# A change to a kernel

A Trainium2 kernel in Tile. Each change is traced through the code before it is run; then its result is given, and at the end why.

## The inputs

From the reference program:

~~~python
D_MODEL = 2048
BATCH = 1
SEQ = 256
DEPTH = 2
HEAD_DIM = 128
MIX_WIDTH = D_MODEL
GDN_HEADS = MIX_WIDTH // (2 * HEAD_DIM)
GDN_WIDTH = GDN_HEADS * HEAD_DIM
LRU_WIDTH = MIX_WIDTH - GDN_WIDTH
LRU_BLOCK = HEAD_DIM
LRU_BLOCKS = LRU_WIDTH // LRU_BLOCK
FOX_HEADS = MIX_WIDTH // (2 * HEAD_DIM)
FOX_WIDTH = FOX_HEADS * HEAD_DIM
MOBA_HEADS = (MIX_WIDTH - FOX_WIDTH) // HEAD_DIM
MOBA_WIDTH = MOBA_HEADS * HEAD_DIM
CONV_WIDTH = 4
GDN_CHUNK = 64
LRU_C = 8.0
FOX_Q_BLOCK = 128
MOBA_BLOCK = 256
MOBA_TOPK = 3
MOBA_Q_CHUNK = 16
ROPE_THETA = 500000.0
ROPE_DIM = HEAD_DIM // 4
D_FF = ((8 * D_MODEL + 3 * 256 - 1) // (3 * 256)) * 256
NORM_EPS = 1e-6
N_EVEN = (DEPTH + 1) // 2
N_ODD = DEPTH // 2
AB_SIZES = (GDN_WIDTH, GDN_WIDTH, GDN_WIDTH, GDN_WIDTH, GDN_HEADS, GDN_HEADS, LRU_WIDTH, LRU_WIDTH)
AB_IN = 4 * GDN_WIDTH + 2 * GDN_HEADS + 2 * LRU_WIDTH
CD_SIZES = (FOX_WIDTH, FOX_WIDTH, FOX_WIDTH, FOX_HEADS, MOBA_WIDTH, MOBA_WIDTH, MOBA_WIDTH)
~~~

The reference program's inputs, by name, type and shape:

~~~text
x: float32 [1, 256, 2048]
ab_norm: float32 [1, 2048]
ab_w_in: float32 [1, 2048, 6160]
ab_conv_qkv: float32 [1, 4, 3072]
ab_a_log: float32 [1, 8]
ab_dt_bias: float32 [1, 8]
ab_out_norm: float32 [1, 128]
ab_lru_conv_w: float32 [1, 4, 1024]
ab_lru_conv_b: float32 [1, 1024]
ab_lru_wa: float32 [1, 8, 128, 128]
ab_lru_ba: float32 [1, 1024]
ab_lru_wx: float32 [1, 8, 128, 128]
ab_lru_bx: float32 [1, 1024]
ab_lru_lambda: float32 [1, 1024]
ab_w_out: float32 [1, 2048, 2048]
cd_norm: float32 [1, 2048]
cd_w_in: float32 [1, 2048, 6152]
cd_f_bias: float32 [1, 8]
cd_w_out: float32 [1, 2048, 2048]
ffn_norm: float32 [2, 2048]
ffn_w_gate: float32 [2, 2048, 5632]
ffn_w_up: float32 [2, 2048, 5632]
ffn_w_down: float32 [2, 5632, 2048]
final_norm: float32 [2048]
~~~

## The kernel

This version passes the check below. Parts that the changes do not touch are left out, as marked.

~~~python
import concourse.bass as bass
from concourse import mybir
from concourse.mybir import dt
F32, F32R, I32 = dt.float32, dt.float32r, dt.int32
AF = mybir.ActivationFunctionType
ALU = mybir.AluOpType
AX = mybir.AxisListType
PSUM = bass.MemoryType.PSUM
D = 2048
T = 256
NK = D // 128
NH = 8
FF = 5632
NJ = FF // 128
EPS = 1e-6
SCALE = 128 ** -0.5
_COLS = [("n0", 16), ("n1", 16), ("n2", 16), ("n3", 16), ("cq", 96), ("cl", 32), ("clb", 8),
         ("lba", 8), ("lbx", 8), ("lam", 8), ("on", 1), ("alog", 8), ("dtb", 8), ("fb", 8)]
COL, _o = {}, 0
for _n, _w in _COLS:
    COL[_n] = (_o, _o + _w)
    _o += _w
NCOL = _o
_TABS = [("ident", 128), ("ones", 128), ("vm", 128), ("u", 128), ("mz", 128), ("mneg", 128), ("md", 128),
         ("lm", 160), ("i32", 32), ("cos", 256), ("sin", 256)]
TAB, _o = {}, 0
for _n, _w in _TABS:
    TAB[_n] = (_o, _o + _w)
    _o += _w
NTAB = _o
def body(tc, A, out, dbg=None):
    nc = tc.nc
    PE, S, V, G = nc.tensor, nc.scalar, nc.vector, nc.gpsimd
# ... lines 34 to 36 left out
    pool = lambda name, bufs, **kw: es.enter_context(tc.tile_pool(name=name, bufs=bufs, **kw))
    cst = pool("cst", 1)
    res = pool("res", 1)
    ogp = pool("og", 3)
    wr = pool("wr", 3)
    wh = pool("wh", 2)
    wl = pool("wl", 2)
    mx = pool("mx", 1)
    acc = pool("acc", 4, space=PSUM)
    msp = pool("msp", 4, space=PSUM)
    def ms(shape, name):
        return msp.tile(shape, F32, tag="ms", name=name)
    h = res.tile([128, 2, D], F32, name="h")
    X = res.tile([128, NK, 2, T], F32R, name="X")
    tab = cst.tile([128, NTAB], F32, name="tab")
    col = cst.tile([128, NCOL], F32, name="col")
    for g in range(4):
        nc.sync.dma_start(h[:, :, g * 512:(g + 1) * 512], A["x"][:, :, g * 512:(g + 1) * 512])
        if g == 0:
            nc.sync.dma_start(tab, A["tab"])
            nc.sync.dma_start(col, A["col"])
    tb = {n: tab[:, a:b] for n, (a, b) in TAB.items()}
    cl = {n: col[:, a:b] for n, (a, b) in COL.items()}
    lm = tb["lm"].rearrange("p (l n) -> p l n", l=5)
    def rsqrt(y, x, tmp):
        V.tensor_scalar(out=tmp.bitcast(I32), in0=x.bitcast(I32), scalar1=1, scalar2=None, op0=ALU.logical_shift_right)
        V.tensor_scalar(out=y.bitcast(I32), in0=tmp.bitcast(I32), scalar1=-1, scalar2=0x5F3759DF,
                        op0=ALU.mult, op1=ALU.add)
        for _ in range(3):
            V.tensor_tensor(out=tmp, in0=y, in1=y, op=ALU.mult)
            V.scalar_tensor_tensor(out=tmp, in0=tmp, scalar=-0.5, in1=x, op0=ALU.mult, op1=ALU.mult)
            V.scalar_tensor_tensor(out=y, in0=tmp, scalar=1.5, in1=y, op0=ALU.add, op1=ALU.mult)
    def log1p_exp_negabs(y, x, n, name):
        u = mx.tile([128, n], F32, name=name + "_u", tag="sm", bufs=12)
        z = mx.tile([128, n], F32, name=name + "_z", tag="sm", bufs=12)
        z2 = mx.tile([128, n], F32, name=name + "_z2", tag="sm", bufs=12)
        V.scalar_tensor_tensor(out=u, in0=x, scalar=-1.0, in1=x, op0=ALU.mult, op1=ALU.min)
        S.activation(u, u, AF.Exp)
        V.tensor_scalar_add(z, u, 2.0)
        V.reciprocal(z, z)
        V.tensor_tensor(out=z, in0=z, in1=u, op=ALU.mult)
        V.tensor_tensor(out=z2, in0=z, in1=z, op=ALU.mult)
        V.tensor_scalar(out=y, in0=z2, scalar1=2.0 / 19, scalar2=2.0 / 17, op0=ALU.mult, op1=ALU.add)
        for c in (15, 13, 11, 9, 7, 5, 3, 1):
            V.tensor_tensor(out=y, in0=y, in1=z2, op=ALU.mult)
            V.tensor_scalar_add(y, y, 2.0 / c)
        V.tensor_tensor(out=y, in0=y, in1=z, op=ALU.mult)
    def unit(src):
        raw = wr.tile([128, 2048], F32, name="raw")
        nc.sync.dma_start(raw, src)
        hi = wh.tile([128, 2048], F32R, name="whi")
        lo = wl.tile([128, 2048], F32R, name="wlo")
        for i in range(2):
            s = slice(i * 1024, (i + 1) * 1024)
            S.copy(hi[:, s], raw[:, s])
            V.tensor_sub(lo[:, s], raw[:, s], hi[:, s].bitcast(F32))
        return hi, lo
    def wstat(src):
        hi, lo = unit(src)
        hi, lo = (t.rearrange("p (k n) -> p k n", n=128) for t in (hi, lo))
        P = acc.tile([128, T], F32, name="Pw", tag="acc")
        for k in range(NK):
            PE.matmul(P, hi[:, k], X[:, k, 0], start=k == 0, stop=False)
            PE.matmul(P, hi[:, k], X[:, k, 1], start=False, stop=False)
            PE.matmul(P, lo[:, k], X[:, k, 0], start=False, stop=k == NK - 1)
        return P
    def xstat(xk, srcs):
        Ps = [acc.tile([128, 512], F32, name=f"Px{t}", tag="acc") for t in range(2)]
# ... lines 105 to 117 left out
    ssp = res.tile([128, 2, 4], F32, name="ssp")
    nrm = {}
    def sumsq(g):
        for t in range(2):
            j = mx.tile([128, 512], F32, name="junk", tag="t2", bufs=4)
            S.activation(j, h[:, t, g * 512:(g + 1) * 512], AF.Square, accum_out=ssp[:, t, g:g + 1])
    def to_x(g, w):
        for kt in range(4 * g, 4 * g + 4):
            P = ms([128, T], "Pt")
            for t in range(2):
                PE.transpose(P[:, t * 128:(t + 1) * 128], h[:, t, kt * 128:(kt + 1) * 128], tb["ident"])
            S.activation(X[:, kt, 0], P, AF.Copy, scale=w[:, kt:kt + 1])
            V.scalar_tensor_tensor(out=X[:, kt, 1], in0=P, scalar=w[:, kt:kt + 1], in1=X[:, kt, 0].bitcast(F32),
                                   op0=ALU.mult, op1=ALU.subtract)
    def rstd(bc=True):
        x = mx.tile([128, 2], F32, name="rx", tag="sm", bufs=12)
        tmp = mx.tile([128, 2], F32, name="rt", tag="sm", bufs=12)
        rs = res.tile([128, 2], F32, name="rs", tag="rs", bufs=2)
        V.tensor_reduce(out=x, in_=ssp, axis=AX.X, op=ALU.add)
        V.tensor_scalar(out=x, in0=x, scalar1=1.0 / D, scalar2=EPS, op0=ALU.mult, op1=ALU.add)
        rsqrt(rs, x, tmp)
        nrm["rs"] = rs
        if not bc:
            return
        dg = mx.tile([128, 2, 128], F32, name="dg", tag="t1", bufs=7)
        P = ms([128, 2, 128], "Prb")
        for t in range(2):
            V.tensor_scalar_mul(dg[:, t], tb["ident"], rs[:, t:t + 1])
            PE.matmul(P[:, t], tb["ones"], dg[:, t], start=True, stop=True)
        rb = res.tile([128, T], F32, name="rb", tag="rb", bufs=2)
        S.copy(rb, P.rearrange("p a b -> p (a b)"))
        nrm["rb"] = rb
    def out_proj(xk, srcs4, then=None):
        for g in range(4):
            Ps = xstat(xk, srcs4(g))
            for t in range(2):
                hs = h[:, t, g * 512:(g + 1) * 512]
                V.tensor_tensor(out=hs, in0=Ps[t], in1=hs, op=ALU.add)
            if then:
                then(g)
    def norm_then(w):
        def f(g):
            sumsq(g)
            to_x(g, w)
        return f
    def ffn(L, then):
        gu, dn = A[f"gu{L}"], A[f"dn{L}"]
        j = 0
        for piece in (16, 16, 12):
            tiles = []
            for jj in range(piece):
                if jj % 8 == 0:
                    tiles.append(ogp.tile([128, 8, 2, T], F32R, name="gt", tag="og"))
                dst = tiles[-1][:, jj % 8]
                Pg = wstat(gu[2 * j])
                a = mx.tile([128, T], F32, name="fa", tag="t1", bufs=7)
                V.tensor_tensor(out=a, in0=Pg, in1=nrm["rb"], op=ALU.mult)
                S.activation(a, a, AF.Silu)
                Pu = wstat(gu[2 * j + 1])
                b = mx.tile([128, T], F32, name="fb", tag="t1", bufs=7)
                V.tensor_tensor(out=b, in0=Pu, in1=nrm["rb"], op=ALU.mult)
                G.tensor_tensor(out=b, in0=a, in1=b, op=ALU.mult)
                S.copy(dst[:, 0], b)
                V.tensor_sub(dst[:, 1], b, dst[:, 0].bitcast(F32))
                j += 1
            last = j == NJ
            j0 = (j - piece) // 4
            out_proj(lambda k: tiles[k // 8][:, k % 8], lambda g: [dn[g, j0 + u] for u in range(piece // 4)],
                     then if last else None)
    def small_proj(src, n):
        raw = mx.tile([128, NK, n], F32, name="sraw", tag="t1", bufs=7)
        nc.sync.dma_start(raw, src)
        hi = mx.tile([128, NK, n], F32R, name="shi", tag="t1", bufs=7)
        lo = mx.tile([128, NK, n], F32R, name="slo", tag="t1", bufs=7)
        S.copy(hi, raw)
        V.tensor_sub(lo, raw, hi.bitcast(F32))
        P = ms([128, 2, n], "Ps")
        for t in range(2):
            ts = slice(t * 128, (t + 1) * 128)
            for k in range(NK):
                PE.matmul(P[:, t], X[:, k, 0, ts], hi[:, k], start=k == 0, stop=False)
                PE.matmul(P[:, t], X[:, k, 0, ts], lo[:, k], start=False, stop=False)
                PE.matmul(P[:, t], X[:, k, 1, ts], hi[:, k], start=False, stop=k == NK - 1)
        o = mx.tile([128, 2, n], F32, name="so", tag="so", bufs=1)
        for t in range(2):
            V.tensor_scalar_mul(o[:, t], P[:, t], nrm["rs"][:, t:t + 1])
        return o
    def conv(P, w, bias=None, dst=None):
        xp = mx.tile([128, T + 3], F32, name="xp", tag="xp", bufs=3)
        G.memset(xp[:, 0:3], 0.0)
        V.tensor_tensor(out=xp[:, 3:], in0=P, in1=nrm["rb"], op=ALU.mult)
        c = dst if dst is not None else mx.tile([128, T], F32, name="cv", tag="t1", bufs=7)
        if bias is None:
            V.tensor_scalar_mul(c, xp[:, 0:T], w[:, 0:1])
        else:
            V.tensor_scalar(out=c, in0=xp[:, 0:T], scalar1=w[:, 0:1], scalar2=bias, op0=ALU.mult, op1=ALU.add)
        for i in range(1, 4):
            V.scalar_tensor_tensor(out=c, in0=xp[:, i:i + T], scalar=w[:, i:i + 1], in1=c, op0=ALU.mult, op1=ALU.add)
        return c
    def mixer0():
        W = A["w0w"]
        ba = small_proj(A["w0s"], 16)
        beta = mx.tile([128, 2, NH], F32, name="beta")
        gg = mx.tile([128, 2, NH], F32, name="gg")
        S.activation(beta, ba[:, :, 0:NH], AF.Sigmoid)
        ea = mx.tile([128, NH], F32, name="ea")
        S.activation(ea, cl["alog"], AF.Exp)
        xa = mx.tile([128, 2, NH], F32, name="xa", tag="sm", bufs=12)
        for t in range(2):
            V.tensor_tensor(out=xa[:, t], in0=ba[:, t, NH:], in1=cl["dtb"], op=ALU.add)
        xaf, ggf = (t.rearrange("p a b -> p (a b)") for t in (xa, gg))
        log1p_exp_negabs(ggf, xaf, 16, "sp")
        V.scalar_tensor_tensor(out=ggf, in0=xaf, scalar=0.0, in1=ggf, op0=ALU.max, op1=ALU.add)
        for t in range(2):
            V.scalar_tensor_tensor(out=gg[:, t], in0=gg[:, t], scalar=-1.0, in1=ea, op0=ALU.mult, op1=ALU.mult)
        Pc = ms([128, 2, 16], "Pcum")
        PE.matmul(Pc[:, 0], tb["u"], ggf, start=True, stop=True)
        PE.matmul(Pc[:, 1], tb["vm"], ggf, start=True, stop=True)
        eG = mx.tile([128, 2, 2, NH], F32, name="eG")
        S.activation(eG.rearrange("p a b c -> p a (b c)"), Pc, AF.Exp)
        c8 = mx.tile([128, 2, 8], F32, name="c8")
        nl = mx.tile([128, 8], F32, name="nl", tag="sm", bufs=12)
        V.tensor_scalar_mul(nl, cl["lam"], -1.0)
        log1p_exp_negabs(c8[:, 1], nl, 8, "sl")
        V.scalar_tensor_tensor(out=c8[:, 1], in0=nl, scalar=0.0, in1=c8[:, 1], op0=ALU.max, op1=ALU.add)
        V.tensor_scalar_mul(c8[:, 1], c8[:, 1], 8.0)
        V.tensor_scalar_mul(c8[:, 0], c8[:, 1], -1.0)
        Ol = ogp.tile([128, 8, 2, T], F32R, name="Ol", tag="og")
        sc1 = ogp.tile([128, 2, 8, T], F32, name="lsc", tag="og")
        hsq = ogp.tile([128, 2, 8, T], F32, name="lhs", tag="og")
        R, XI, HS = sc1[:, 0], sc1[:, 1], hsq[:, 0]
        for half in range(2):
            ns = range(4 * half, 4 * half + 4)
            for n in ns:
                lw = mx.tile([128, 2, 128], F32, name="lw", tag="t1", bufs=7)
                nc.sync.dma_start(lw, A["lruw"][n])
                P = wstat(W[n])
                xc = conv(P, cl["cl"][:, 4 * n:4 * n + 4], cl["clb"][:, n:n + 1])
                Pg = ms([128, 2, T], "Pgate")
                PE.matmul(Pg[:, 0], lw[:, 0], xc, start=True, stop=True)
                PE.matmul(Pg[:, 1], lw[:, 1], xc, start=True, stop=True)
                S.activation(R[:, n], Pg[:, 0], AF.Sigmoid, bias=cl["lba"][:, n:n + 1])
                S.activation(XI[:, n], Pg[:, 1], AF.Sigmoid, bias=cl["lbx"][:, n:n + 1])
                G.tensor_tensor(out=XI[:, n], in0=XI[:, n], in1=xc, op=ALU.mult)
            aas, ts = {}, {}
            for n in ns:
                a, t = hsq[:, 1, n % 4], hsq[:, 1, 4 + n % 4]
                S.activation(t, R[:, n], AF.Tanh, scale=c8[:, 1, n:n + 1])
                S.activation(a, R[:, n], AF.Exp, scale=c8[:, 0, n:n + 1])
                d = mx.tile([128, T], F32, name="ld", tag="t1", bufs=7)
                V.tensor_scalar_add(d, t, 1.0)
                V.reciprocal(d, d)
                V.scalar_tensor_tensor(out=t, in0=t, scalar=2.0, in1=d, op0=ALU.mult, op1=ALU.mult)
                aas[n], ts[n] = a, t
            for n in ns:
                t, a = ts[n], aas[n]
                S.activation(t, t, AF.Sqrt)
                G.tensor_tensor(out=t, in0=t, in1=XI[:, n], op=ALU.mult)
                V.tensor_tensor_scan(out=HS[:, n], data0=a, data1=t, initial=0.0, op0=ALU.mult, op1=ALU.add)
        for n in range(8):
            P = wstat(W[8 + n])
            u = mx.tile([128, T], F32, name="ly", tag="t1", bufs=7)
            V.tensor_tensor(out=u, in0=P, in1=nrm["rb"], op=ALU.mult)
            S.activation(u, u, AF.Gelu_apprx_tanh)
            G.tensor_tensor(out=u, in0=u, in1=HS[:, n], op=ALU.mult)
            S.copy(Ol[:, n, 0], u)
            V.tensor_sub(Ol[:, n, 1], u, Ol[:, n, 0].bitcast(F32))
        Od = None
        heads = {}
        def head_proj(hd):
            qk = mx.tile([128, 2, 2, 128], F32, name="qk", tag="qk", bufs=5)
            vt = mx.tile([128, 2, 128], F32, name="vt", tag="vt", bufs=5)
            kt = mx.tile([128, 128], F32, name="kt", tag="kt", bufs=5)
            w = lambda i: cl["cq"][:, 4 * (8 * i + hd):4 * (8 * i + hd) + 4]
            for which, wi in ((0, 1), (1, 0)):
                P = wstat(W[16 + 3 * hd + which])
                c = conv(P, w(wi))
                S.activation(qk[:, :, which], c.rearrange("p (a b) -> p a b", a=2), AF.Silu)
            P = wstat(W[16 + 3 * hd + 2])
            c = conv(P, w(2))
            S.activation(c, c, AF.Silu)
            Pv = ms([128, 3, 128], "Pvt")
            for ch in range(2):
                PE.transpose(Pv[:, ch], c[:, ch * 128:(ch + 1) * 128], tb["ident"])
            PE.transpose(Pv[:, 2], qk[:, 0, 0], tb["ident"])
            S.copy(vt, Pv[:, 0:2])
            S.copy(kt, Pv[:, 2])
            sq = mx.tile([128, 2, 2, 128], F32, name="sq", tag="t2", bufs=4)
            S.activation(sq, qk, AF.Square)
            Pss = ms([128, 2, 2], "Pss")
            for ch in range(2):
                for which in range(2):
                    PE.matmul(Pss[:, which, ch:ch + 1], sq[:, ch, which], tb["ones"][:, 0:1], start=True, stop=True)
            x = mx.tile([128, 2, 2], F32, name="ssx", tag="sm", bufs=12)
            tmp = mx.tile([128, 2, 2], F32, name="sst", tag="sm", bufs=12)
            r = mx.tile([128, 2, 2], F32, name="ssr", tag="ssr", bufs=6)
            V.tensor_scalar_add(x, Pss, EPS)
            rsqrt(r, x, tmp)
            cc = mx.tile([128, 7, 2], F32, name="cc", tag="cc", bufs=6)
            bt = beta[:, :, hd]
# ... lines 318 to 325 left out
        def group(gr, Od, zsil):
            hds = range(4 * gr, 4 * gr + 4)
            sc = ogp.tile([128, 4, 8, 128], F32, name="gsc", tag="og")
            C, At, Cd, Px = (sc[:, i] for i in range(4))
            G.memset(Px, 0.0)
            for hh, hd in enumerate(hds):
                qk, vt, kt, cc = heads[hd]
                vg = mx.tile([128, 2, 128], F32, name="vg", tag="t1", bufs=7)
                Pd = ms([128, 2, 128], "Pd")
                for ch in range(2):
                    G.tensor_scalar_mul(vg[:, ch], tb["vm"], gg[:, ch, hd:hd + 1])
                    PE.matmul(Pd[:, ch], vg[:, ch], tb["u"], start=True, stop=True)
                dec = mx.tile([128, 2, 128], F32, name="dec", tag="t1", bufs=7)
                S.activation(dec, Pd, AF.Exp)
                G.tensor_tensor(out=dec, in0=dec, in1=tb["u"].unsqueeze(1).to_broadcast([128, 2, 128]), op=ALU.mult)
                Pk = ms([128, 2, 2, 128], "Pkk")
                for ch in range(2):
                    PE.matmul(Pk[:, ch].rearrange("p a b -> p (a b)"), qk[:, ch, 0],
                              qk[:, ch].rearrange("p a b -> p (a b)"), start=True, stop=True)
                for ch in range(2):
                    m = 4 * ch + hh
                    V.scalar_tensor_tensor(out=C[:, m], in0=Pk[:, ch, 0], scalar=cc[:, 3, ch:ch + 1], in1=dec[:, ch],
                                           op0=ALU.mult, op1=ALU.mult)
                    V.scalar_tensor_tensor(out=At[:, m], in0=Pk[:, ch, 1], scalar=cc[:, 0, ch:ch + 1], in1=dec[:, ch],
                                           op0=ALU.mult, op1=ALU.mult)
                    G.tensor_tensor(out=Cd[:, m], in0=C[:, m], in1=tb["md"], op=ALU.mult)
            Xi = mx.tile([128, 8, 32], F32, name="Xi", tag="xi", bufs=1)
            Vc = mx.tile([128, 8, 32], F32, name="Vc", tag="t1", bufs=7)
            def bc(t):
                return t.unsqueeze(1).to_broadcast([128, 8, 32])
            def to_px():
                for q in range(4):
                    s = slice(32 * q, 32 * q + 32)
                    V.transpose(out=Px[s, :, s], in_=Xi[s])
            for q in range(4):
                s = slice(32 * q, 32 * q + 32)
                V.transpose(out=Vc[s], in_=Cd[s, :, s])
            V.tensor_tensor(out=Vc, in0=Vc, in1=bc(lm[:, 0]), op=ALU.mult)
            V.scalar_tensor_tensor(out=Xi, in0=Vc, scalar=-1.0, in1=bc(tb["i32"]), op0=ALU.mult, op1=ALU.add)
            to_px()
            for lv in range(1, 5):
                P1 = ms([128, 8, 32], "Pi1")
                for m in range(8):
                    PE.matmul(P1[:, m], Cd[:, m], Xi[:, m], start=True, stop=True)
                V1 = mx.tile([128, 8, 32], F32, name="V1", tag="t1", bufs=7)
                V.tensor_tensor(out=V1, in0=P1, in1=bc(lm[:, lv]), op=ALU.mult)
                P2 = ms([128, 8, 32], "Pi2")
                for m in range(8):
                    PE.matmul(P2[:, m], Px[:, m], V1[:, m], start=True, stop=True)
                V.tensor_tensor(out=Xi, in0=Xi, in1=P2, op=ALU.subtract)
                to_px()
            P1 = ms([128, 8, 32], "Pi3")
            V1 = mx.tile([128, 8, 32], F32, name="V3", tag="t1", bufs=7)
            P2 = ms([128, 8, 32], "Pi4")
            for b0 in (0, 64):
                lo_, hi_ = slice(b0, b0 + 32), slice(b0 + 32, b0 + 64)
                for m in range(8):
                    PE.matmul(P1[hi_, m], C[lo_, m, hi_], Xi[lo_, m], start=True, stop=True)
                S.copy(V1[hi_], P1[hi_])
                for m in range(8):
                    PE.matmul(P2[lo_, m], V1[hi_, m], Px[hi_, m, hi_], start=True, stop=True)
                V.tensor_scalar_mul(Px[lo_, :, hi_], P2[lo_], -1.0)
            Sst = None
            for ch in range(2):
                z = mx.tile([128, 4, 128], F32, name="zv", tag="t2", bufs=4)
                Pks = None
                if ch == 1:
                    Pks = ms([128, 4, 128], "Pks")
                    for hh, hd in enumerate(hds):
                        PE.matmul(Pks[:, hh], heads[hd][0][:, 1, 0], Sst[:, hh], start=True, stop=True)
                for hh, hd in enumerate(hds):
                    qk, vt, kt, cc = heads[hd]
                    V.tensor_scalar_mul(z[:, hh], vt[:, ch], cc[:, 4, ch:ch + 1])
                    if ch == 1:
                        V.scalar_tensor_tensor(out=z[:, hh], in0=Pks[:, hh], scalar=cc[:, 6, 1:2], in1=z[:, hh],
                                               op0=ALU.mult, op1=ALU.add)
                Py = ms([128, 4, 128], "Py")
                for hh in range(4):
                    PE.matmul(Py[:, hh], Px[:, 4 * ch + hh], z[:, hh], start=True, stop=True)
                y = mx.tile([128, 4, 128], F32, name="y", tag="t2", bufs=4)
                S.copy(y, Py)
                Pc1 = ms([128, 4, 128], "Pc1")
                c1 = mx.tile([128, 4, 128], F32, name="c1", tag="t2", bufs=4)
                for hh in range(4):
                    PE.matmul(Pc1[64:128, hh], C[0:64, 4 * ch + hh, 64:128], y[0:64, hh], start=True, stop=True)
                S.copy(c1[64:128], Pc1[64:128])
                Pc2 = ms([128, 4, 128], "Pc2")
                for hh in range(4):
                    PE.matmul(Pc2[64:128, hh], Px[64:128, 4 * ch + hh, 64:128], c1[64:128, hh], start=True, stop=True)
# ... lines 415 to 418 left out
                if ch == 0:
# ... lines 420 to 422 left out
                    PS = ms([128, 4, 128], "PS")
                    for hh, hd in enumerate(hds):
                        PE.matmul(PS[:, hh], heads[hd][2], vs[:, hh], start=True, stop=True)
                    Sst = mx.tile([128, 4, 128], F32, name="Sst", tag="Sst", bufs=1)
# ... lines 427 to 430 left out
                o = mx.tile([128, 4, 128], F32, name="orw", tag="orw", bufs=1)
# ... lines 432 to 441 left out
                so = mx.tile([128, 4], F32, name="sso", tag="sm", bufs=12)
                for hh in range(4):
                    j = mx.tile([128, 128], F32, name="junk2", tag="t2", bufs=4)
                    S.activation(j, o[:, hh], AF.Square, accum_out=so[:, hh:hh + 1])
                rq = mx.tile([128, 4], F32, name="rq4", tag="sm", bufs=12)
                r2 = mx.tile([128, 4], F32, name="rq4b", tag="sm", bufs=12)
# ... lines 448 to 452 left out
                r3 = mx.tile([128, 4], F32, name="rq4c", tag="sm", bufs=12)
# ... lines 454 to 458 left out
                PT = ms([128, 4, 128], "PT")
# ... lines 460 to 465 left out
        Od = ogp.tile([128, 8, 2, T], F32R, name="Od", tag="og")
        def zproj(zg):
            zsil = mx.tile([128, 2, 512], F32, name="zsil", tag="zs", bufs=1)
            Ps = xstat(lambda k: X[:, k], [A["w0x"][zg, u] for u in range(4)])
            for t in range(2):
                S.activation(zsil[:, t], Ps[t], AF.Silu, scale=nrm["rs"][:, t:t + 1])
            return zsil
# ... lines 473 to 483 left out
    def mixer1():
        W = A["w1w"]
        ff = small_proj(A["w1s"], 8)
        lf = mx.tile([128, 2, NH], F32, name="lf")
        xf = mx.tile([128, 2, NH], F32, name="xf", tag="sm", bufs=12)
# ... lines 489 to 492 left out
        V.scalar_tensor_tensor(out=lff, in0=xff, scalar=0.0, in1=lff, op0=ALU.min, op1=ALU.subtract)
        vv = ogp.tile([128, 2, 2, 1024], F32, name="vv", tag="og")
        Of = ogp.tile([128, 8, 2, T], F32R, name="Of", tag="og")
        Om = ogp.tile([128, 8, 2, T], F32R, name="Om", tag="og")
        def values(i):
            for g in range(2):
                Ps = xstat(lambda k: X[:, k], [A["w1x"][2 * i + g, u] for u in range(4)])
                for t in range(2):
                    V.tensor_scalar_mul(vv[:, i, t, g * 512:(g + 1) * 512], Ps[t], nrm["rs"][:, t:t + 1])
        def attend(i, hd, q, k, O):
            sc = ms([128, 3, 128], "Psc")
            if i == 0:
                bf = mx.tile([128, 3, 128], F32, name="bf", tag="t2", bufs=4)
                G.tensor_scalar_mul(bf[:, 0], tb["vm"], lf[:, 0, hd:hd + 1])
                G.tensor_scalar_mul(bf[:, 1:3].rearrange("p a b -> p (a b)"), tab[:, TAB["ones"][0]:TAB["vm"][1]],
                                    lf[:, 1, hd:hd + 1])
# ... lines 509 to 516 left out
            p = mx.tile([128, 3, 128], F32, name="pr", tag="t2", bufs=4)
            m = mx.tile([128, 2], F32, name="mxx", tag="sm", bufs=12)
            s = mx.tile([128, 2], F32, name="sxx", tag="sm", bufs=12)
            blocks = (p[:, 0], p[:, 1:3].rearrange("p a b -> p (a b)"))
            V.tensor_tensor(out=p[:, 0], in0=sc[:, 0], in1=tb["mneg"], op=ALU.add)
            V.tensor_tensor(out=blocks[1], in0=wide, in1=tab[:, TAB["mz"][0]:TAB["mneg"][1]], op=ALU.add)
# ... lines 523 to 530 left out
            PT = ms([128, 3, 128], "PpT")
            for b in range(3):
                PE.transpose(PT[:, b], p[:, b], tb["ident"])
            pt = mx.tile([128, 3, 128], F32, name="pt", tag="t2", bufs=4)
# ... lines 535 to 542 left out
        def qk_head(i, hd):
            r = []
            pair = mx.tile([128, 2, T], F32, name="qkt", tag="qk", bufs=5)
            for which in range(2):
                P = wstat(W[16 * i + 2 * hd + which])
# ... lines 548 to 550 left out
                if i == 1:
                    sw = mx.tile([32, T], F32, name="sw", tag="t1", bufs=7)
                    V.stream_shuffle(sw, t[0:32], rot)
                    V.tensor_tensor(out=sw, in0=sw, in1=tb["sin"][0:32], op=ALU.mult)
                    V.tensor_tensor(out=t[0:32], in0=t[0:32], in1=tb["cos"][0:32], op=ALU.mult)
                    V.tensor_tensor(out=t[0:32], in0=t[0:32], in1=sw, op=ALU.add)
                r.append(t)
            return r
        for i, O in ((0, Of), (1, Om)):
            values(i)
# ... lines 561 to 564 left out
        out_proj(lambda k: Of[:, k], lambda g: [wo[g, 0], wo[g, 1]])
        out_proj(lambda k: Om[:, k], lambda g: [wo[g, 2], wo[g, 3]], norm_then(cl["n3"]))
    def dump(n):
        if n in dbg:
            nc.sync.dma_start(dbg[n], h)
    stages = A.get("stages", "0f1f")
    for g in range(4):
        sumsq(g)
        to_x(g, cl["n0"])
    rstd()
    if "0" in stages:
# ... lines 576 to 578 left out
    if "f" in stages:
        ffn(0, norm_then(cl["n2"]))
        dump("h1")
        rstd()
    if "1" in stages:
        mixer1()
        dump("h2")
        rstd()
    if "g" in stages or stages == "0f1f":
        ffn(1, sumsq)
        rstd(bc=False)
    if stages == "0f1f":
        fw = ogp.tile([128, D], F32, name="fw", tag="og")
        nc.sync.dma_start(fw, A["fw"].to_broadcast([128, D]))
        fo = ogp.tile([128, 2, D], F32, name="fo", tag="og")
        for t in range(2):
            for g in range(2):
                s = slice(g * 1024, (g + 1) * 1024)
                V.scalar_tensor_tensor(out=fo[:, t, s], in0=h[:, t, s], scalar=nrm["rs"][:, t:t + 1], in1=fw[:, s],
                                       op0=ALU.mult, op1=ALU.mult)
                nc.sync.dma_start(out[:, t, s], fo[:, t, s])
    es.close()
def layout(inputs):
    import numpy as np
    I = {k: np.asarray(v) for k, v in inputs.items()}
    f = np.float32
    ca = np.ascontiguousarray
    def wtiles(w, cols):
        return ca(np.stack([w[:, c:c + 128].reshape(-1, 128, 128).transpose(1, 0, 2).reshape(128, -1) for c in cols]))
    def xgroups(w, cols):
        return ca(np.stack([w[:, c:c + 512].reshape(-1, 4, 128, 512).transpose(0, 2, 1, 3).reshape(-1, 128, 2048)
                            for c in cols]))
    r = {}
# ... lines 612 to 627 left out
    for L, n in ((0, "ab_w_out"), (1, "cd_w_out")):
        r[f"wo{L}"] = xgroups(I[n][0], [512 * g for g in range(4)])
        gw, uw, dw = I["ffn_w_gate"][L], I["ffn_w_up"][L], I["ffn_w_down"][L]
        gt, ut = (wtiles(w, [128 * j for j in range(NJ)]) for w in (gw, uw))
        r[f"gu{L}"] = ca(np.stack([gt, ut], 1).reshape(2 * NJ, 128, 2048))
        r[f"dn{L}"] = xgroups(dw, [512 * g for g in range(4)])
    r["lruw"] = ca(np.stack([I["ab_lru_wa"][0], I["ab_lru_wx"][0]]).transpose(1, 2, 0, 3))
    r["fw"] = I["final_norm"].reshape(1, D)
    feat = lambda v: v.reshape(-1, 128).T
    rep = lambda v: np.repeat(v.reshape(1, -1), 128, 0)
    taps = lambda w: w.reshape(4, -1, 128).transpose(2, 1, 0).reshape(128, -1)
    parts = dict(n0=feat(I["ab_norm"][0]), n1=feat(I["ffn_norm"][0]), n2=feat(I["cd_norm"][0]), n3=feat(I["ffn_norm"][1]),
                 cq=taps(I["ab_conv_qkv"][0]), cl=taps(I["ab_lru_conv_w"][0]), clb=feat(I["ab_lru_conv_b"][0]),
                 lba=feat(I["ab_lru_ba"][0]), lbx=feat(I["ab_lru_bx"][0]), lam=feat(I["ab_lru_lambda"][0]),
                 on=I["ab_out_norm"][0].reshape(128, 1), alog=rep(I["ab_a_log"][0]), dtb=rep(I["ab_dt_bias"][0]),
                 fb=rep(I["cd_f_bias"][0]))
    r["col"] = ca(np.concatenate([parts[n] for n, _ in _COLS], 1))
    i = np.arange(128)
    i32 = i % 32
    j32 = np.arange(32)
    lms = []
    for b in (1, 2, 4, 8, 16):
        lms.append((i32[:, None] // (2 * b) == j32[None] // (2 * b)) & (i32[:, None] // b % 2 == 1) & (j32[None] // b % 2 == 0))
    half = 16
    inv = 500000.0 ** (-np.arange(half) / half)
    ang = np.arange(T)[None, :] * inv.astype(f)[:, None].astype(np.float64)
    cos, sin = np.zeros((128, T)), np.zeros((128, T))
    cos[0:16] = cos[16:32] = np.cos(ang)
    sin[0:16], sin[16:32] = -np.sin(ang), np.sin(ang)
    t = dict(ident=np.eye(128), ones=np.ones((128, 128)), vm=i[:, None] > i[None], u=i[:, None] <= i[None],
             mz=np.zeros((128, 128)), mneg=np.where(i[None] <= i[:, None], 0.0, -1e30),
             md=(i[:, None] < i[None]) & (i[:, None] // 32 == i[None] // 32),
             lm=np.concatenate(lms, 1), i32=i32[:, None] == j32[None], cos=cos, sin=sin)
    r["tab"] = ca(np.concatenate([np.asarray(t[n], f) for n, _ in _TABS], 1))
    return r
def kernel(**inputs):
    import numpy as np
    import concourse.bacc as _bacc
    import concourse.tile as _tile
    from concourse.bass_utils import run_bass_kernel_spmd as _run
    nc = _bacc.Bacc("TRN2", target_bir_lowering=False, num_devices=1)
    arrays = layout(inputs)
    A = {n: nc.dram_tensor(f"in_{n}", a.shape, dt.from_np(a.dtype), kind="ExternalInput").ap() for n, a in arrays.items()}
    out = nc.dram_tensor("out_h", (128, 2, D), F32, kind="ExternalOutput").ap()
    with _tile.TileContext(nc) as tc:
        body(tc, A, out)
    r = _run(nc, [{f"in_{n}": a for n, a in arrays.items()}], core_ids=[0])
    return np.ascontiguousarray(r.results[0]["out_h"].transpose(1, 0, 2).reshape(1, T, D))
~~~

## The check

Each version is built for the chip and then run in the instruction-level simulator with its race detector on. The run must end, and the outputs must be finite and agree with the reference within bounds. A version can fail by a data race, a semaphore race, a deadlock, NaN or inf, wrong values, a read of memory that it has not written, or a refusal by the build. The simulator fills memory that was never written with NaN and refuses most reads of bytes that still belong to an earlier tile. Tile gives a tile its slot at its first write; tiles of one tag take their slots in the order in which the code first writes them, while other ready work may be reordered; a deadlock over slots is found when the kernel is built. The race detector takes semaphore waits and drains, with what follows from them, as order. Queue order serves between TensorE's matmuls and transposes, except in the row-tile case below; on another engine it does not order a compute instruction's write after an earlier compute instruction's read, whatever the distance. It also counts as data races, when nothing orders them, two engines on one PSUM bank and 32-partition quadrant, reads included; two matmuls from different row tiles of one tiling mode into one bank and quadrant; and two Pool instructions in which different Q7 cores both read or both write the same 16 partitions, the cores being counted from each operand's start partition. A wait on an engine's compute instruction covers its earlier compute instructions. Most reads of SBUF or PSUM bytes last written under another tensor's name are refused, padding included.

## Change 1, to the kernel above

~~~diff
--- before.py
+++ after.py
@@ -21,8 +21,8 @@
     COL[_n] = (_o, _o + _w)
     _o += _w
 NCOL = _o
-_TABS = [("ident", 128), ("ones", 128), ("vm", 128), ("u", 128), ("mz", 128), ("mneg", 128), ("md", 128),
-         ("lm", 160), ("i32", 32), ("cos", 256), ("sin", 256)]
+_TABS = [("ident", 128), ("ones", 128), ("vm", 128), ("u", 128), ("mz", 128), ("mneg", 128), ("mb", 128),
+         ("ml", 32), ("i16", 16), ("half", 2), ("e16", 16), ("e8", 8), ("cos", 256), ("sin", 256)]
 TAB, _o = {}, 0
 for _n, _w in _TABS:
     TAB[_n] = (_o, _o + _w)
@@ -57,7 +57,6 @@
             nc.sync.dma_start(col, A["col"])
     tb = {n: tab[:, a:b] for n, (a, b) in TAB.items()}
     cl = {n: col[:, a:b] for n, (a, b) in COL.items()}
-    lm = tb["lm"].rearrange("p (l n) -> p l n", l=5)
     def rsqrt(y, x, tmp):
         V.tensor_scalar(out=tmp.bitcast(I32), in0=x.bitcast(I32), scalar1=1, scalar2=None, op0=ALU.logical_shift_right)
         V.tensor_scalar(out=y.bitcast(I32), in0=tmp.bitcast(I32), scalar1=-1, scalar2=0x5F3759DF,
@@ -187,20 +186,23 @@
     def small_proj(src, n):
         raw = mx.tile([128, NK, n], F32, name="sraw", tag="t1", bufs=7)
         nc.sync.dma_start(raw, src)
-        hi = mx.tile([128, NK, n], F32R, name="shi", tag="t1", bufs=7)
-        lo = mx.tile([128, NK, n], F32R, name="slo", tag="t1", bufs=7)
-        S.copy(hi, raw)
-        V.tensor_sub(lo, raw, hi.bitcast(F32))
-        P = ms([128, 2, n], "Ps")
+        w = mx.tile([128, NK, 2, n], F32R, name="sw2", tag="t2", bufs=4)
+        S.copy(w[:, :, 0], raw)
+        V.tensor_sub(w[:, :, 1], raw, w[:, :, 0].bitcast(F32))
+        P = ms([2 * n, 2 * T], "Ps")
+        for k in range(NK):
+            PE.matmul(P, w[:, k].rearrange("p a b -> p (a b)"), X[:, k].rearrange("p a b -> p (a b)"),
+                      start=k == 0, stop=k == NK - 1)
+        sp = mx.tile([2 * n, 2, T], F32, name="sp", tag="t2", bufs=4)
+        S.copy(sp.rearrange("p a b -> p (a b)"), P)
+        Q = ms([128, 2, n], "Psq")
+        e = tb[f"e{n}"][0:2 * n]
         for t in range(2):
-            ts = slice(t * 128, (t + 1) * 128)
-            for k in range(NK):
-                PE.matmul(P[:, t], X[:, k, 0, ts], hi[:, k], start=k == 0, stop=False)
-                PE.matmul(P[:, t], X[:, k, 0, ts], lo[:, k], start=False, stop=False)
-                PE.matmul(P[:, t], X[:, k, 1, ts], hi[:, k], start=False, stop=k == NK - 1)
+            for i in range(2):
+                PE.matmul(Q[:, t], sp[:, i, t * 128:(t + 1) * 128], e, start=i == 0, stop=i == 1)
         o = mx.tile([128, 2, n], F32, name="so", tag="so", bufs=1)
         for t in range(2):
-            V.tensor_scalar_mul(o[:, t], P[:, t], nrm["rs"][:, t:t + 1])
+            V.tensor_scalar_mul(o[:, t], Q[:, t], nrm["rs"][:, t:t + 1])
         return o
     def conv(P, w, bias=None, dst=None):
         xp = mx.tile([128, T + 3], F32, name="xp", tag="xp", bufs=3)
@@ -235,45 +237,40 @@
         PE.matmul(Pc[:, 1], tb["vm"], ggf, start=True, stop=True)
         eG = mx.tile([128, 2, 2, NH], F32, name="eG")
         S.activation(eG.rearrange("p a b c -> p a (b c)"), Pc, AF.Exp)
-        c8 = mx.tile([128, 2, 8], F32, name="c8")
+        c8 = mx.tile([128, 8], F32, name="c8")
         nl = mx.tile([128, 8], F32, name="nl", tag="sm", bufs=12)
         V.tensor_scalar_mul(nl, cl["lam"], -1.0)
-        log1p_exp_negabs(c8[:, 1], nl, 8, "sl")
-        V.scalar_tensor_tensor(out=c8[:, 1], in0=nl, scalar=0.0, in1=c8[:, 1], op0=ALU.max, op1=ALU.add)
-        V.tensor_scalar_mul(c8[:, 1], c8[:, 1], 8.0)
-        V.tensor_scalar_mul(c8[:, 0], c8[:, 1], -1.0)
+        log1p_exp_negabs(c8, nl, 8, "sl")
+        V.scalar_tensor_tensor(out=c8, in0=nl, scalar=0.0, in1=c8, op0=ALU.max, op1=ALU.add)
+        V.tensor_scalar_mul(c8, c8, 8.0)
         Ol = ogp.tile([128, 8, 2, T], F32R, name="Ol", tag="og")
         sc1 = ogp.tile([128, 2, 8, T], F32, name="lsc", tag="og")
         hsq = ogp.tile([128, 2, 8, T], F32, name="lhs", tag="og")
         R, XI, HS = sc1[:, 0], sc1[:, 1], hsq[:, 0]
-        for half in range(2):
-            ns = range(4 * half, 4 * half + 4)
-            for n in ns:
-                lw = mx.tile([128, 2, 128], F32, name="lw", tag="t1", bufs=7)
-                nc.sync.dma_start(lw, A["lruw"][n])
-                P = wstat(W[n])
-                xc = conv(P, cl["cl"][:, 4 * n:4 * n + 4], cl["clb"][:, n:n + 1])
-                Pg = ms([128, 2, T], "Pgate")
-                PE.matmul(Pg[:, 0], lw[:, 0], xc, start=True, stop=True)
-                PE.matmul(Pg[:, 1], lw[:, 1], xc, start=True, stop=True)
-                S.activation(R[:, n], Pg[:, 0], AF.Sigmoid, bias=cl["lba"][:, n:n + 1])
-                S.activation(XI[:, n], Pg[:, 1], AF.Sigmoid, bias=cl["lbx"][:, n:n + 1])
-                G.tensor_tensor(out=XI[:, n], in0=XI[:, n], in1=xc, op=ALU.mult)
-            aas, ts = {}, {}
-            for n in ns:
-                a, t = hsq[:, 1, n % 4], hsq[:, 1, 4 + n % 4]
-                S.activation(t, R[:, n], AF.Tanh, scale=c8[:, 1, n:n + 1])
-                S.activation(a, R[:, n], AF.Exp, scale=c8[:, 0, n:n + 1])
-                d = mx.tile([128, T], F32, name="ld", tag="t1", bufs=7)
-                V.tensor_scalar_add(d, t, 1.0)
-                V.reciprocal(d, d)
-                V.scalar_tensor_tensor(out=t, in0=t, scalar=2.0, in1=d, op0=ALU.mult, op1=ALU.mult)
-                aas[n], ts[n] = a, t
-            for n in ns:
-                t, a = ts[n], aas[n]
-                S.activation(t, t, AF.Sqrt)
-                G.tensor_tensor(out=t, in0=t, in1=XI[:, n], op=ALU.mult)
-                V.tensor_tensor_scan(out=HS[:, n], data0=a, data1=t, initial=0.0, op0=ALU.mult, op1=ALU.add)
+        Tt = hsq[:, 1]
+        for n in range(8):
+            lw = mx.tile([128, 2, 128], F32, name="lw", tag="t1", bufs=7)
+            nc.sync.dma_start(lw, A["lruw"][n])
+            P = wstat(W[n])
+            xc = conv(P, cl["cl"][:, 4 * n:4 * n + 4], cl["clb"][:, n:n + 1])
+            Pg = ms([128, 2, T], "Pgate")
+            PE.matmul(Pg[:, 0], lw[:, 0], xc, start=True, stop=True)
+            PE.matmul(Pg[:, 1], lw[:, 1], xc, start=True, stop=True)
+            S.activation(R[:, n], Pg[:, 0], AF.Sigmoid, bias=cl["lba"][:, n:n + 1])
+            S.activation(XI[:, n], Pg[:, 1], AF.Sigmoid, bias=cl["lbx"][:, n:n + 1])
+            G.tensor_tensor(out=XI[:, n], in0=XI[:, n], in1=xc, op=ALU.mult)
+            V.tensor_scalar_mul(R[:, n], R[:, n], c8[:, n:n + 1])
+        for b in (slice(0, 4), slice(4, 8)):
+            S.activation(Tt[:, b], R[:, b], AF.Tanh)
+            S.activation(R[:, b], R[:, b], AF.Exp, scale=-1.0)
+        for n in range(8):
+            G.tensor_tensor(out=HS[:, n], in0=R[:, n], in1=R[:, n], op=ALU.mult)
+            V.scalar_tensor_tensor(out=Tt[:, n], in0=HS[:, n], scalar=1.0, in1=Tt[:, n], op0=ALU.add, op1=ALU.mult)
+        for b in (slice(0, 4), slice(4, 8)):
+            S.activation(Tt[:, b], Tt[:, b], AF.Sqrt)
+        for n in range(8):
+            G.tensor_tensor(out=Tt[:, n], in0=Tt[:, n], in1=XI[:, n], op=ALU.mult)
+            V.tensor_tensor_scan(out=HS[:, n], data0=R[:, n], data1=Tt[:, n], initial=0.0, op0=ALU.mult, op1=ALU.add)
         for n in range(8):
             P = wstat(W[8 + n])
             u = mx.tile([128, T], F32, name="ly", tag="t1", bufs=7)
@@ -326,7 +323,7 @@
         def group(gr, Od, zsil):
             hds = range(4 * gr, 4 * gr + 4)
             sc = ogp.tile([128, 4, 8, 128], F32, name="gsc", tag="og")
-            C, At, Cd, Px = (sc[:, i] for i in range(4))
+            C, At, Cb, Px = (sc[:, i] for i in range(4))
             G.memset(Px, 0.0)
             for hh, hd in enumerate(hds):
                 qk, vt, kt, cc = heads[hd]
@@ -348,32 +345,44 @@
                                            op0=ALU.mult, op1=ALU.mult)
                     V.scalar_tensor_tensor(out=At[:, m], in0=Pk[:, ch, 1], scalar=cc[:, 0, ch:ch + 1], in1=dec[:, ch],
                                            op0=ALU.mult, op1=ALU.mult)
-                    G.tensor_tensor(out=Cd[:, m], in0=C[:, m], in1=tb["md"], op=ALU.mult)
+                    G.tensor_tensor(out=Cb[:, m], in0=C[:, m], in1=tb["mb"], op=ALU.mult)
             Xi = mx.tile([128, 8, 32], F32, name="Xi", tag="xi", bufs=1)
             Vc = mx.tile([128, 8, 32], F32, name="Vc", tag="t1", bufs=7)
-            def bc(t):
-                return t.unsqueeze(1).to_broadcast([128, 8, 32])
+            L = mx.tile([128, 8, 16], F32, name="L16", tag="l16", bufs=3)
+            Xs = mx.tile([128, 8, 16], F32, name="X16", tag="l16", bufs=3)
+            tmp = mx.tile([128, 8, 16], F32, name="tmp16", tag="l16", bufs=3)
             def to_px():
                 for q in range(4):
                     s = slice(32 * q, 32 * q + 32)
                     V.transpose(out=Px[s, :, s], in_=Xi[s])
             for q in range(4):
                 s = slice(32 * q, 32 * q + 32)
-                V.transpose(out=Vc[s], in_=Cd[s, :, s])
-            V.tensor_tensor(out=Vc, in0=Vc, in1=bc(lm[:, 0]), op=ALU.mult)
-            V.scalar_tensor_tensor(out=Xi, in0=Vc, scalar=-1.0, in1=bc(tb["i32"]), op0=ALU.mult, op1=ALU.add)
+                V.transpose(out=Vc[s], in_=C[s, :, s])
+            V.tensor_tensor(out=Vc, in0=Vc, in1=tb["ml"].unsqueeze(1).to_broadcast([128, 8, 32]), op=ALU.mult)
+            V.tensor_tensor(out=L, in0=Vc[:, :, 0:16], in1=Vc[:, :, 16:32], op=ALU.add)
+            V.tensor_copy(Xs, tb["i16"].unsqueeze(1).to_broadcast([128, 8, 16]))
+            for l in range(15):
+                n = l + 1
+                if l == 0:
+                    V.tensor_tensor(out=Xs[:, :, 0:1], in0=Xs[:, :, 0:1], in1=L[:, :, 0:1], op=ALU.subtract)
+                    continue
+                V.stream_shuffle(tmp[:, :, 0:n], Xs[:, :, 0:n], [l] * 16 + [16 + l] * 16)
+                V.tensor_tensor(out=tmp[:, :, 0:n], in0=tmp[:, :, 0:n], in1=L[:, :, l:l + 1].to_broadcast([128, 8, n]),
+                                op=ALU.mult)
+                V.tensor_tensor(out=Xs[:, :, 0:n], in0=Xs[:, :, 0:n], in1=tmp[:, :, 0:n], op=ALU.subtract)
+            for i in range(2):
+                V.tensor_scalar_mul(Xi[:, :, 16 * i:16 * i + 16], Xs, tb["half"][:, i:i + 1])
             to_px()
-            for lv in range(1, 5):
-                P1 = ms([128, 8, 32], "Pi1")
-                for m in range(8):
-                    PE.matmul(P1[:, m], Cd[:, m], Xi[:, m], start=True, stop=True)
-                V1 = mx.tile([128, 8, 32], F32, name="V1", tag="t1", bufs=7)
-                V.tensor_tensor(out=V1, in0=P1, in1=bc(lm[:, lv]), op=ALU.mult)
-                P2 = ms([128, 8, 32], "Pi2")
-                for m in range(8):
-                    PE.matmul(P2[:, m], Px[:, m], V1[:, m], start=True, stop=True)
-                V.tensor_tensor(out=Xi, in0=Xi, in1=P2, op=ALU.subtract)
-                to_px()
+            P1 = ms([128, 8, 32], "Pi1")
+            for m in range(8):
+                PE.matmul(P1[:, m], Cb[:, m], Xi[:, m], start=True, stop=True)
+            V1 = mx.tile([128, 8, 32], F32, name="V1", tag="t1", bufs=7)
+            S.copy(V1, P1)
+            P2 = ms([128, 8, 32], "Pi2")
+            for m in range(8):
+                PE.matmul(P2[:, m], Px[:, m], V1[:, m], start=True, stop=True)
+            V.tensor_tensor(out=Xi, in0=Xi, in1=P2, op=ALU.subtract)
+            to_px()
             P1 = ms([128, 8, 32], "Pi3")
             V1 = mx.tile([128, 8, 32], F32, name="V3", tag="t1", bufs=7)
             P2 = ms([128, 8, 32], "Pi4")
@@ -585,18 +594,26 @@
         dump("h2")
         rstd()
     if "g" in stages or stages == "0f1f":
-        ffn(1, sumsq)
+        fw = ogp.tile([128, D], F32, name="fw", tag="og")
+        fo = ogp.tile([128, 2, D], F32, name="fo", tag="og")
+        def last(g):
+            sumsq(g)
+            if g == 0:
+                nc.sync.dma_start(fw, A["fw"].to_broadcast([128, D]))
+            for t in range(2):
+                s = slice(g * 512, (g + 1) * 512)
+                V.tensor_tensor(out=fo[:, t, s], in0=h[:, t, s], in1=fw[:, s], op=ALU.mult)
+        ffn(1, last)
         rstd(bc=False)
     if stages == "0f1f":
-        fw = ogp.tile([128, D], F32, name="fw", tag="og")
-        nc.sync.dma_start(fw, A["fw"].to_broadcast([128, D]))
-        fo = ogp.tile([128, 2, D], F32, name="fo", tag="og")
-        for t in range(2):
-            for g in range(2):
-                s = slice(g * 1024, (g + 1) * 1024)
-                V.scalar_tensor_tensor(out=fo[:, t, s], in0=h[:, t, s], scalar=nrm["rs"][:, t:t + 1], in1=fw[:, s],
-                                       op0=ALU.mult, op1=ALU.mult)
-                nc.sync.dma_start(out[:, t, s], fo[:, t, s])
+        for g in range(4):
+            for t in range(2):
+                o = fo[:, t, g * 512:(g + 1) * 512]
+                if (g + t) % 2:
+                    S.activation(o, o, AF.Copy, scale=nrm["rs"][:, t:t + 1])
+                else:
+                    V.tensor_scalar_mul(o, o, nrm["rs"][:, t:t + 1])
+                nc.sync.dma_start(out[:, t, g * 512:(g + 1) * 512], o)
     es.close()
 def layout(inputs):
     import numpy as np
@@ -643,11 +660,9 @@
                  fb=rep(I["cd_f_bias"][0]))
     r["col"] = ca(np.concatenate([parts[n] for n, _ in _COLS], 1))
     i = np.arange(128)
-    i32 = i % 32
+    b16 = i // 16
     j32 = np.arange(32)
-    lms = []
-    for b in (1, 2, 4, 8, 16):
-        lms.append((i32[:, None] // (2 * b) == j32[None] // (2 * b)) & (i32[:, None] // b % 2 == 1) & (j32[None] // b % 2 == 0))
+    ml = (i[:, None] // 16 % 2 == j32[None] // 16) & (j32[None] % 16 < i[:, None] % 16)
     half = 16
     inv = 500000.0 ** (-np.arange(half) / half)
     ang = np.arange(T)[None, :] * inv.astype(f)[:, None].astype(np.float64)
@@ -656,8 +671,10 @@
     sin[0:16], sin[16:32] = -np.sin(ang), np.sin(ang)
     t = dict(ident=np.eye(128), ones=np.ones((128, 128)), vm=i[:, None] > i[None], u=i[:, None] <= i[None],
              mz=np.zeros((128, 128)), mneg=np.where(i[None] <= i[:, None], 0.0, -1e30),
-             md=(i[:, None] < i[None]) & (i[:, None] // 32 == i[None] // 32),
-             lm=np.concatenate(lms, 1), i32=i32[:, None] == j32[None], cos=cos, sin=sin)
+             mb=(b16[:, None] + 1 == b16[None]) & (b16[:, None] % 2 == 0),
+             ml=ml, i16=i[:, None] % 16 == np.arange(16)[None], half=b16[:, None] % 2 == np.arange(2)[None],
+             e16=i[:, None] % 16 == np.arange(16)[None], e8=i[:, None] % 8 == np.arange(8)[None],
+             cos=cos, sin=sin)
     r["tab"] = ca(np.concatenate([np.asarray(t[n], f) for n, _ in _TABS], 1))
     return r
 def kernel(**inputs):
~~~

### Trace

1. Hunks in diff order.
 - `_TABS`: drops `md`, `lm`, `i32`; adds `mb` 128, `ml` 32, `i16` 16, `half` 2, `e16` 16, `e8` 8. `lm` view removed.
 - `small_proj`: `w` and `sp` in tag `t2`, PSUM `Ps` [2n,512] and `Psq`.
 - LRU: `c8` becomes [128,8]; `Tt = hsq[:, 1]`; `R` scaled and exponentiated in place; `HS` holds a square for a while.
 - `group`: `Cb` replaces `Cd`; new tag `l16`, bufs=3, [128,8,16]; 16-wide solve by `stream_shuffle`, then one doubling level.
 - Tail: `fw`, `fo` (tag `og`) first written inside `ffn(1, last)`; scaling and stores after `rstd`.
 - `layout`: new masks.

2. Tables. Do the widths match the arrays? NTAB = 7·128 + 32 + 16 + 2 + 16 + 8 + 512 = 1482. `ml` is (128,1) against (1,32), `half` is (128,2), `e8` is (128,8). `tab[:, TAB["mz"][0]:TAB["mneg"][1]]` and the `ones`..`vm` slice keep their neighbours. `r["tab"]` concatenates by `_TABS`. Closed.

3. `small_proj`, n=16. `w[:, k]` is [128,32], `X[:, k]` is [128,512], P is [32,512] fp32, exactly one 2 KiB bank. k=0 starts and k=15 stops. Rows are hi then lo, columns are X hi then X lo, so all four products are there. `sp` copies partitions 0..31; `e16[0:32]` has ones at p%16==c, so Q[:,t] sums hi and lo rows over i=0,1. For n=8, `e8[0:16]` does the same. Does the second group's `start` clear the first's bits? The Trainium skill's PSUM page says first_mm clears the whole bank's bits, not data; group t=0 ends at i=1 before t=1 starts in queue order. Closed. `w` is 16·2·16·4 = 2048 bytes and `sp` 2048, equal to the `t2` slot.

4. LRU algebra. With y = c8·r, R becomes exp(-y), HS = exp(-2y), Tt = tanh(y)(1+exp(-2y)) = 1-exp(-2y). The old 2t/(1+t) is the same quantity. The scan uses R and sqrt·XI. Is `S.activation(R[:, b], R[:, b], AF.Exp, scale=-1.0)` a write after Tanh's read on one engine, unordered by the queue? Tile tracks RAW, WAR and WAW from access history and emits the waits. HS[:, n] is read by the V product, then rewritten by the V scan; the scan waits for G's Tt product, which waits for Sqrt, which waits for that V product. Closed by that chain. `Ol`, `lsc`, `lhs` fill three `og` slots.

5. Solve. `Vc` transposes the 32-blocks of C. `ml` keeps the matching 16-half and j%16 < p%16, so `L` is strictly lower 16×16. Trip l=0: column 0 of Xs loses L[:,0], row 0 being e0. Trip l=7: shuffle takes row 7 (23 in the second half), columns 0..7, multiplies by L[:,7], subtracts. Trip l=14: columns 0..14 update row 15. Row l is final by then and has nonzeros only in columns 0..l. tmp[:, :, 0:n] is written in full before its read. Operands start at partition 0, so no quadrant mismatch arises. The 32-entry mask is taken per 32-partition group, in line with a 32-way permute; the Trainium skill does not spell out the 128-partition form.
 `half` spreads Xs into Xi; Px holds its transposes. Cb keeps i in an even 16-block and t in the next one: P1 = L21·X11, P2 = X22·P1, Xi -= P2. Correct values.

6. Tail slots. The last piece (12) holds two `gt` tiles; `fw` takes the third slot. `fo`'s first write at g=0 needs a slot held by `gt`, which is read until g=3. Is that a cycle? The g=2 and g=3 matmuls need `acc` slots freed by `V.tensor_tensor(out=hs, ...)`, and none of those reads `fo`. Other ready work may pass the blocked `fo` write, and no later `og` tile is queued behind it. So `fo` waits for the g=3 matmuls and then runs; h is not written again. All four slices of `fo` and `fw` are written before being read. ACT Copy with a [128,1] scale is legal. Closed, on the scheduler's reordering.

7. SBUF space. `l16` is a new tag of 3·512 = 1536 bytes. Is there room? Bytes per partition, 32-byte padding:
 - res: h 16384, X 32768, ssp 32, rs 64, rb 2048: 51296.
 - cst: tab 1482·4 = 5928, padded 5952; col 249·4 = 996, padded 1024: 6976.
 - og 49152, wr 24576, wh 16384, wl 16384: 106496.
 - mx: sm 768, t1 7168, t2 8192, so 128, xp 3·1056 = 3168, beta 64, gg 64, ea 32, eG 128, c8 32, qk 10240, vt 5120, kt 2560, ssr 192, cc 384, xi 1024, l16 1536, Sst 2048, orw 2048, zs 4096, lf 64: 49056.
 Total 51296 + 6976 + 106496 + 49056 = 213824.

8. The Trainium skill's SBUF page gives 224 KiB active less 16 KiB of descriptor scratch, about 208 KiB = 212992. The total is 832 bytes over. Does the count hold for the passing code? There tab is 6400 (+448), c8 64 (+32), l16 absent (-1536): 212768, which is 224 bytes under. So the count agrees with a kernel that builds, and only just.

9. Can anything printed give the bytes back? All pools are opened once in `body` and stay open to `es.close()`. No `bufs` falls in the diff, and `t1` keeps 7·1024 because `fa`, `dg` and `lw` are still 1 KiB. Tab and c8 return only 480 bytes against 1536. Left-out parts of `group`, `attend`, `head_proj`, `mixer1` could hold further tags, which only add. The remaining doubt is that the page says about 208 KiB, and how the builder packs tags is not printed.

10. Weighing. Algebra, PSUM, slots and waits close. The riskiest slot access is `fo`'s first write, closed by independent g=1..3 work. The one fault left is the `l16` tag: 213824 bytes against 212992, met at allocation before anything runs and the same on every schedule. The forecast is that the build refuses for lack of SBUF, with doubt only about the exact limit.

Verdict before the run: the build refuses it (chance of passing: 36 in 100).

### Result

The version was refused by the build.

~~~text
ValueError: Not enough space for pool "mx" with 47.90625 kb per partition, max_allocated=0 in MemoryType.SB. There was 46.9375 kb per partition left
  Pool allocated at kernel.py:37
  line 690, in kernel: body(tc, A, out)
  line 617, in body: es.close()
~~~

## Trying a fix

Step 7 found it: the new `l16` tag's 1536 bytes bring `mx` to its 49056, the message's 47.90625 kb, against 46.9375 kb left. That is 992 bytes over, more than step 8's 832. `L16`, `X16` and `tmp16` can share existing slots; `t1` has seven of 1024 bytes.

~~~diff
--- before.py
+++ after.py
@@ -349,7 +349,7 @@
             Xi = mx.tile([128, 8, 32], F32, name="Xi", tag="xi", bufs=1)
             Vc = mx.tile([128, 8, 32], F32, name="Vc", tag="t1", bufs=7)
-            L = mx.tile([128, 8, 16], F32, name="L16", tag="l16", bufs=3)
-            Xs = mx.tile([128, 8, 16], F32, name="X16", tag="l16", bufs=3)
-            tmp = mx.tile([128, 8, 16], F32, name="tmp16", tag="l16", bufs=3)
+            L = mx.tile([128, 8, 16], F32, name="L16", tag="t1", bufs=7)
+            Xs = mx.tile([128, 8, 16], F32, name="X16", tag="t1", bufs=7)
+            tmp = mx.tile([128, 8, 16], F32, name="tmp16", tag="t1", bufs=7)
             def to_px():
                 for q in range(4):
~~~

`mx` falls by 1536 to 47520 bytes, 544 under the 48064 left. In `group`, `Vc`, `L16`, `X16`, `tmp16`, `V1` and `V3` are at most six of the seven `t1` slots, with `vg` and `dec` done, so no slot cycle should arise. The refusal may have hidden a second fault: the 128-partition `stream_shuffle` on a stepped view, or the late first write of `fo`. Those carry most of the remaining doubt. Chance of passing: 85 in 100.

The patched version passed the check.

The run confirms that space was the only fault the check met: `fo` and the 128-partition `stream_shuffle` pass too, though nothing was run on a chip. The patch cures the fault and keeps the 16-wide solve. It gives up the solve's own slots, so those tiles share seven with the other `t1` users. The forecast's six counts the printed tiles of `group`.

## Why change 1 failed

The rule is that all pools open at once must fit together in one partition. It comes from the message, with the Trainium skill's SBUF page giving about 208 KiB.

What protected the code before the change was 64 bytes: `mx` needed 47552 with 47616 left. The change gives back 448 bytes of `tab` and 32 of `c8`, so the new tag makes the net growth 1056 bytes.

On a chip. The build refuses this version, so no program exists and nothing reaches a chip.

The trace in hindsight. Step 7's sum decided it: its figure for `mx` is the message's to the byte. That also settles step 9's question about the left-out parts: they add no bytes to `mx` beyond the printed tags.

Step 8 is false in two numbers. "The total is 832 bytes over" should be 992, and the passing code was not "224 bytes under" but 64. It took the limit as 212992; the message's 48064 left plus the counted 164768 gives 212832, 160 less. Where those 160 bytes go is not printed. Step 10 repeats the 212992.

Step 6's slot argument for `fo` in tag `og` holds for the check: the patched version leaves those lines as they were and passes. Steps 3 to 5, on the projections, the LRU and the solve, came through the same run.

To carry over. When a change adds a pool tag, enlarges one or raises its `bufs` in a kernel whose SBUF pools are nearly full, add up every tag with its `bufs` and 32-byte padding, and set the added bytes against those the same change gives back. An overrun of under 1 KiB is enough for a refusal.
